# A change to a kernel

A Trainium2 kernel in raw Bass. Each change is traced through the code before it is run; then its result is given, and at the end why.

## The inputs

From the reference program:

~~~python
D_MODEL = 1024
BATCH = 1
SEQ = 128
DEPTH = 1
DEC_BATCH = 1
DEC_SEQ = 1024
PAST_LEN = 128
GRID_W = 64
POS_BASE = 10000.0
EPS = 1e-6
N_MOD = 6
N_DIR = 2
D_MIX = D_MODEL
D_ML = D_MIX // 2
N_ML_HEADS = 4
ML_HEAD = D_ML // N_ML_HEADS
ML_CHUNK = 64
N_GATE = N_DIR * 2 * N_ML_HEADS
D_RG = D_MIX - D_ML
N_RG_BLOCKS = 8
RG_BLOCK = D_RG // N_RG_BLOCKS
RG_C = 8.0
CONV_W = 4
CONV_PAD_LEFT = 2
D_IN = 4 * D_ML + N_GATE + 2 * D_RG
N_EXPERTS = 64
TOP_K = 8
N_GROUPS = 8
TOPK_GROUPS = 4
D_EXPERT = 256
D_SHARED = 256
ROUTED_SCALE = 2.5
MOE_BLOCK = 128
kernel_name = 'hybrid_mlstm_rglru_moe_diffusion_step'
~~~

The reference program's inputs, by name, type and shape:

~~~text
x_prompt: float32 [1, 128, 1024]
x_sample: float32 [1, 1024, 1024]
c: float32 [1, 1024]
state_mlstm_C: float32 [1, 1, 2, 4, 128, 128]
state_mlstm_n: float32 [1, 1, 2, 4, 128]
state_mlstm_m: float32 [1, 1, 2, 4]
state_rglru_h: float32 [1, 1, 2, 512]
c_ctx: float32 [1024]
w_ada: float32 [1, 1024, 6144]
b_ada: float32 [1, 6144]
norm1: float32 [1, 1024]
w_in: float32 [1, 1024, 3088]
mlstm_gate_bias: float32 [1, 2, 2, 4]
mlstm_norm: float32 [1, 512]
rg_conv_w: float32 [1, 4, 512]
rg_conv_b: float32 [1, 512]
rg_wa: float32 [1, 2, 8, 64, 64]
rg_ba: float32 [1, 2, 512]
rg_wx: float32 [1, 2, 8, 64, 64]
rg_bx: float32 [1, 2, 512]
rg_lambda: float32 [1, 2, 512]
rg_norm: float32 [1, 512]
w_out: float32 [1, 1024, 1024]
norm2: float32 [1, 1024]
router_w: float32 [1, 1024, 64]
router_bias: float32 [1, 64]
exp_w1: float32 [1, 64, 1024, 256]
exp_w3: float32 [1, 64, 1024, 256]
exp_w2: float32 [1, 64, 256, 1024]
shared_w1: float32 [1, 1024, 256]
shared_w3: float32 [1, 1024, 256]
shared_w2: float32 [1, 256, 1024]
norm_final: float32 [1024]
~~~

## The kernel

This version passes the check below. Parts that the changes do not touch are left out, as marked.

~~~python
from contextlib import ExitStack
import concourse.bass as bass
from concourse import mybir
F32 = mybir.dt.float32
BF16 = mybir.dt.bfloat16
F32R = mybir.dt.float32r
I32 = mybir.dt.int32
ALU = mybir.AluOpType
ACT = mybir.ActivationFunctionType
AX = mybir.AxisListType.X
P = 128
D = 1024
KT = D // P
NCTX, NLAT = 128, 1024
N = NCTX + NLAT
NT = N // P
SPANS = [(0, NCTX), (NCTX, 512), (NCTX + 512, 512)]
SEGS = [(0, NCTX), (NCTX, NLAT)]
# ... lines 19 to 21 left out
RT = DRG // P
# ... lines 23 to 26 left out
NE, NGRP, DE = 64, 8, 256
NX = NE + 1
TABLE = 160
NCOL = NT * NX
NSH = NT
WSLOT = 3
# ... lines 33 to 42 left out
C_TOK = C_ONE + P
C_BLK = C_TOK + NT
# ... lines 45 to 51 stand in the diff
    c = np.zeros((P, C_END), np.float32)
    c[:, C_ID:C_ID + P] = np.eye(P)
    c[:, C_TRI:C_TRI + P] = p[:, None] < p[None, :]
    c[:, C_IOTA:C_IOTA + P] = p[None, :]
    c[:, C_NEGF:C_NEGF + P] = np.where(p[:, None] <= p[None, :], 0.0, -BIG)
    c[:, C_NEGB:C_NEGB + P] = np.where(p[:, None] >= p[None, :], 0.0, -BIG)
# ... lines 58 to 62 left out
    c[:, C_COL:C_COL + NE] = NT * np.arange(NE, dtype=np.float32)[None, :] + 1.0
# ... lines 64 to 66 left out
    quarter = D // 4
    omega = (1.0 / (10000.0 ** (np.arange(quarter, dtype=np.float32) / np.float32(quarter)))).astype(np.float32)
    ra = np.arange(NLAT // 64, dtype=np.float32)[:, None] * omega
# ... lines 70 to 78 stand in the diff
class Steps:
    def __init__(self, sem):
        self.sem, self.n = sem, 0
# ... lines 82 to 128 left out
def newton_rsqrt(link, eng, x, y, t, steps=4):
# ... lines 130 to 147 left out
def stage_norm1(nc, a, m):
    with ExitStack() as ctx:
        sb = lambda name, shape, dt=F32: ctx.enter_context(nc.sbuf_tensor(name, shape, dt))
        sem = lambda name: ctx.enter_context(nc.semaphore(name))
# ... lines 152 to 224 left out
        def _(pool):
# ... lines 226 to 228 left out
            for dst, src in small[1:]:
                pool.dma_start(dst, src, allow_slow_non_contiguous=True).then_inc(m.ld, 16)
# ... lines 231 to 296 left out
        def _(act):
# ... lines 298 to 304 left out
            def root(t):
# ... lines 306 to 310 left out
                act.activation(rs[:, t:t + 1], ss[:, t:t + 1], ACT.Sqrt, scale=1.0 / D, bias=m.epsc).then_inc(x_root, 1)
# ... lines 312 to 318 left out
            for kind, t in seq:
                if kind == "mod":
                    bank = ring.drain()
                    act.activation(mrow[t][:, 0:256], bank[0:2, 0:256], ACT.Copy).then_inc(mod_row, 1)
                    act.wait_ge(mod_row, t + 1)
                    ring.drained(act.activation(mrow[t][:, 256:512], bank[32:34, 0:256], ACT.Copy))
# ... lines 325 to 341 left out
        def _(dve):
# ... lines 343 to 350 left out
            def position(t):
                dve.wait_ge(s_x[group[t]], 16 * len(GROUP[group[t]]))
                if t == 0:
                    dve.sem_inc(x_pos, 1)
# ... lines 355 to 366 left out
            def modulation_columns(half):
                dve.wait_ge(cols_in, 2 * (half + 1))
                ks = slice(4 * half, 4 * half + 4)
                part = [col_banks[half][:, 8 * j:8 * (j + 1)].rearrange("p (k s) -> p k s", s=2) for j in (2 * half, 2 * half + 1)]
# ... lines 371 to 393 left out
def stage_rglru(nc, a, o, m):
    with ExitStack() as ctx:
        sb = lambda name, shape, dt=F32: ctx.enter_context(nc.sbuf_tensor(name, shape, dt))
        sem = lambda name: ctx.enter_context(nc.semaphore(name))
# ... lines 398 to 400 left out
        aa, (tr, ti), hb = m.rms, m.gt, m.hb
        rows = sb("rows", [P, 2, N])
# ... lines 403 to 423 left out
        s_win, s_rgw, s_out = m.s_win, m.s_rgw, sem("st_rg")
# ... lines 425 to 433 left out
        block = ctx.enter_context(nc.Block())
# ... lines 435 to 441 stand in the diff
                sp.dma_start(wg[g % NW][:, :, :], w_in[:, :, groups[g]:groups[g] + 256]).then_inc(s_win[g % NW], 16)
            sp.wait_ge(row_d, 4)
            sp.dma_start(o[4][0, 0].rearrange("d h -> h d"), mfin[:, :], allow_slow_non_contiguous=True).then_inc(s_out, 16)
            sp.wait_ge(dir_done, 2 * RT)
            for d in range(2):
                sp.dma_start(feat(o[5][0, 0, d]), fin[:, d, :], allow_slow_non_contiguous=True).then_inc(s_out, 16)
            sp.wait_ge(s_out, 48)
            sp.wait_ge(m.s_table, 16)
        @block.gpsimd
        def _(pool):
            pool.memset(xrp[:, :], 0.0).then_inc(zeroed, 1)
            pool.memset(rows[:, :, :], 0.0).then_inc(zeroed, 1)
# ... lines 454 to 478 left out
        def _(pe):
# ... lines 480 to 487 left out
            def xr(i):
                pe.wait_ge(s_win[i // 2], 16)
                project(i // 2, (i % 2) * P)
                if i % 2:
                    pe.wait_ge(full, ring.n)
                    pe.sem_inc(win_used, 1)
            def gr(i):
# ... lines 495 to 497 left out
                if i == 1:
                    pe.wait_ge(full, ring.n)
                    pe.sem_inc(win_used, 1)
# ... lines 501 to 560 left out
        def _(act):
# ... lines 562 to 566 left out
            def xr(i):
# ... lines 568 to 571 left out
                for t0, nt in SPANS:
                    bank = ring.drain()
                    s = 0 if t0 < NCTX else 1
                    at = starts[s] + 2 + (t0 - SEGS[s][0])
                    ring.drained(act.activation(xrp[:, at:at + nt], bank[:, 0:nt], ACT.Copy))
            def exp_rows(q):
                if q < 3:
                    src = mx[:, :, :] if q == 2 else rows[32 * (q + 1):32 * (q + 1) + H, :, :]
                    act.activation(rows[32 * (q + 1):32 * (q + 1) + H, :, :], src, ACT.Exp, scale=-1.0 if q == 2 else 1.0).then_inc(row_a, 1)
                if q == 2:
                    act.activation(dec[:, :, :], dec[:, :, :], ACT.Exp).then_inc(row_a, 1)
            def gr(i, beside=None):
                for j, (t0, nt) in enumerate(SPANS):
# ... lines 585 to 587 left out
                    ring.drained(act.activation(m.yT[:, i, t0:t0 + nt], bank[:, 0:nt], ACT.Copy))
            def modulation_out(n):
# ... lines 590 to 593 left out
                for q in range(2):
                    act.activation(row[:, :, q, :], MODB[n % 2][32 * q:32 * q + 2, 0:2 * P].rearrange("s (h c) -> s h c", h=2),
                                   ACT.Copy).then_inc(mod_out, 1)
# ... lines 597 to 605 left out
            for i in range(RT):
                for d in range(2):
                    for k in range(2):
                        if k == 0 and (i or d):
                            act.wait_ge(dir_done, 2 * i + d)
                        for t0, nt in SPANS:
                            bank = ring.drain()
                            dst = (tr, ti)[k]
# ... lines 614 to 616 left out
                    hl = hlam[:, d * RT + i:d * RT + i + 1]
# ... lines 618 to 647 left out
        def _(dve):
# ... lines 649 to 686 left out
            def rg_dir(i, d):
# ... lines 688 to 696 left out
                dst = hb[:, :] if d else y
# ... lines 698 to 754 left out
def stage_mlstm(nc, a, o, m):
    with ExitStack() as ctx:
        sb = lambda name, shape, dt=F32: ctx.enter_context(nc.sbuf_tensor(name, shape, dt))
        sem = lambda name: ctx.enter_context(nc.semaphore(name))
# ... lines 759 to 762 left out
        S = sb("S", [P, 2, 2, H, P + 1])
# ... lines 764 to 774 left out
        w_used, s_state, s_out, pset = sem("win_used3"), sem("ld_state"), sem("st_state"), sem("ones_set")
# ... lines 776 to 783 left out
        NP, NG = len(PARTS), len(PARTS) * NSPAN
        loads = [QC] + PARTS * NSPAN + [OC, OC + 256]
        O_AT = 1 + NG
        at = lambda name, shape, offset: nc.alloc_sbuf_tensor_at(name, shape, F32R, offset=offset)
# ... lines 788 to 827 left out
        def _(sp):
            for g, c0 in enumerate(loads):
# ... lines 830 to 834 left out
            sp.wait_ge(w_used, NG)
            for d in range(2):
# ... lines 837 to 842 stand in the diff
                sp.dma_start(o[3][0, 0, d].rearrange("h (d o) -> d h o", o=1), S[:, 0, d, :, P:P + 1],
                             allow_slow_non_contiguous=True).then_inc(s_out, 16)
            sp.wait_ge(full, half_job(BEFORE_W_OUT))
            sp.dma_start(m.hnT[:, :, 0:D], a["w_out"][0].rearrange("(k p) n -> p k n", p=P)).then_inc(m.s_wo, 16)
            sp.wait_ge(full, half_job(len(HALF_TILES) - 1))
            for j, part in enumerate((2, 3, 4)):
                for i in range(2):
                    sp.dma_start(wg[j][:, :, :].rearrange("p k n -> p (k n)")[:, i * D:(i + 1) * D],
                                 m.mods[i:i + 1, part * D:(part + 1) * D].to_broadcast([P, D])).then_inc(m.s_mods, 16)
# ... lines 852 to 854 left out
            sp.dma_start(m.n2row[:, :], a["norm2"].to_broadcast([P, D])).then_inc(m.s_in, 16)
            sp.dma_start(m.rw[:, :, :], a["router_w"][0].rearrange("(k p) n -> p k n", p=P)).then_inc(m.s_in, 16)
            sp.dma_start(m.rt.rbias, a["router_bias"].to_broadcast([P, NE])).then_inc(m.s_in, 16)
            sp.wait_ge(s_out, 64)
# ... lines 859 to 874 left out
        def _(pe):
            ring = Ring(pe, m.ring, full, free)
            def used():
                pe.wait_ge(full, ring.n)
                pe.sem_inc(w_used, 1)
# ... lines 880 to 973 left out
        def _(act):
# ... lines 975 to 985 left out
            def head_rows(dst, scale, h, t0, nt):
                bank = ring.drain()
                ring.drained(act.activation(dst[:, h, t0:t0 + nt], bank[:, 0:nt], ACT.Copy, scale=scale))
            def part_high(i):
# ... lines 990 to 992 left out
                act.activation(w_hi[i % 2], buf(1 + i)[:, :, :], ACT.Copy).then_inc(g_high, 1)
            def high(s, k):
                if s == 0:
                    act.wait_ge(gelu_out, k // 3 + 1)
                elif k < KT - 1:
                    act.wait_ge(x_used, (KT - 1) * (s - 1) + k + 1)
                else:
                    act.wait_ge(w_used, NP * s + 1)
                act.activation(span_high(k), span_raw(s, k), ACT.Copy).then_inc(x_high, 1)
            def part_out(i, c):
                s, at = i // NP, i % NP
# ... lines 1004 to 1084 left out
        def _(dve):
# ... lines 1086 to 1130 left out
            for n in range(-1, U + 2):
# ... lines 1132 to 1171 left out
                if n - 2 in place:
                    k, c = place[n - 2], units[n - 2][1]
                    hb = hbuf[:, c, :, :]
# ... lines 1175 to 1187 left out
        mm = pe.matmul(m.banks[2 + 2 * (t % 2) + half][:, :], m.yT[:, k, t * P:(t + 1) * P], m.wo[:, k, half * 512:(half + 1) * 512],
                       start=(k == 0), stop=(k == KT - 1))
# ... lines 1190 to 1194 left out
        for j, room in enumerate(left):
# ... lines 1196 to 1204 left out
    r.maskb, r.before = ([take(NE, BF16) for _ in range(2)] for _ in range(2))
# ... lines 1206 to 1257 left out
def stage_route(nc, a, m):
    with ExitStack() as ctx:
        sb = lambda name, shape, dt=F32: ctx.enter_context(nc.sbuf_tensor(name, shape, dt))
        sem = lambda name: ctx.enter_context(nc.semaphore(name))
# ... lines 1262 to 1265 left out
        hT = [sb(f"hT4_{j}", [P, KT, P]) for j in range(2)]
# ... lines 1267 to 1272 left out
        s_x2, s_hn = m.s_x2, m.s_hn
        x2_new, x2_sq, x2_root, hn_new, picked = (sem(n) for n in ("x2_new", "x2_sq", "x2_root", "hn2_new", "picked"))
        block = ctx.enter_context(nc.Block())
        @block.sync
        def _(sp):
            def load_x(t):
                if t >= 2:
                    sp.wait_ge(hn_new, t - 1)
                    sp.wait_ge(s_x2[t % 2], 16 * (t // 2))
                sp.dma_start(x[t % 2][:, :], m.x1[t * P:(t + 1) * P, :]).then_inc(s_x[t % 2], 16)
            def store(t):
                rows = slice(t * P, (t + 1) * P)
                sp.wait_ge(x2_new, t + 1)
                sp.dma_start(m.x2[rows, :], x[t % 2][:, :]).then_inc(s_x2[t % 2], 16)
                sp.wait_ge(hn_new, t + 1)
                sp.dma_start(m.hn2[rows, :], hn[t % 2][:, :]).then_inc(s_hn[t % 2], 16)
# ... lines 1289 to 1293 left out
            for e in range(2):
                for half, part in enumerate(up_parts(a, e)):
                    sp.dma_start(m.w13[:, e, half, :, :], part).then_inc(m.s_w[e], 16)
            store(NT - 1)
        @block.gpsimd
        def _(pool):
            slot_rows = m.table.rearrange("p c w -> (p c) w")
            for t in range(NT - 3):
# ... lines 1302 to 1305 left out
                if t == 3:
                    for b in range(2):
                        pool.wait_ge(s_hn[b], 16)
                        pool.dma_start(m.xg[b][:, :], m.hn2[b * P:(b + 1) * P, :]).then_inc(m.gathered[b], 16)
# ... lines 1310 to 1347 left out
        def _(act):
            ring = Ring(act, m.ring, full, free)
            def place_out(t):
# ... lines 1351 to 1353 left out
                ring.drained(act.activation(r.rank[t % 2], bank[:, 0:NE], ACT.Copy))
            for t in range(NT):
# ... lines 1356 to 1360 left out
                act.activation(rs[:, t:t + 1], ss[:, t:t + 1], ACT.Sqrt, scale=1.0 / D, bias=m.epsc).then_inc(x2_root, 1)
                for half in range(2):
                    bank = ring.drain()
                    ring.drained(act.activation(hT[t % 2][:, 4 * half:4 * half + 4, :],
# ... lines 1365 to 1372 left out
        def _(dve):
# ... lines 1374 to 1412 left out
            def slots(t):
# ... lines 1414 to 1421 left out
            for t in range(NT):
                if t + 1 < NT:
                    residual(t + 1)
                if t >= 2:
                    slots(t - 2)
# ... lines 1427 to 1429 left out
def stage_experts(nc, a, o, m):
    with ExitStack() as ctx:
        sb = lambda name, shape, dt=F32: ctx.enter_context(nc.sbuf_tensor(name, shape, dt))
        sem = lambda name: ctx.enter_context(nc.semaphore(name))
        w13 = m.w13
        at_wup = [next_address(nc)]
# ... lines 1436 to 1449 stand in the diff
        ROOTS = [(0, 3), (3, 6), (6, 8), (8, 9)]
        idx_g, idx_s = ([sb(f"idx_{n}{j}", [P, 1], I32) for j in range(2)] for n in "gs")
        y = [sb(f"y{j}", [P, D]) for j in range(2)]
        assert next_address(nc) <= m.at_xg
        b_turn, b_up, b_h, b_down = m.banks[1:3], m.banks[3:5], m.banks[5], m.banks[6:8]
        s_w, s_w2 = m.s_w, [sem(f"ld_w2_{j}") for j in range(WSLOT)]
        s_entry, slotted, s_slots = m.s_entry, m.slotted, sem("ld_slots")
# ... lines 1457 to 1469 stand in the diff
        wd = a["exp_w2"][0].rearrange("e (p j) n -> e p j n", j=2)
        w_high, w_low, xt_low = (sem(n) for n in ("w_high", "w_low", "xT_low"))
        HALVES = [slice(0, 1), slice(1, 2)]
        def batch_of(t):
            return [t0 <= t < t1 for t0, t1 in YPARTS].index(True)
# ... lines 1475 to 1477 left out
        def pairs(eng):
# ... lines 1479 to 1484 stand in the diff
            return entry(eng, bass.ds(q, 1), NE, 1)
        def column(eng, q):
            return entry(eng, bass.ds(q + 2 * P, 1), NCOL - 1)
        @block.sync
        def _(sp):
            def up_weights(e, r=None):
                slot = e % WSLOT
                if r is not None:
                    x = bass.ds(r * WSLOT + (e - 1), 1)
# ... lines 1494 to 1496 left out
                for half in range(2):
                    sp.dma_start(w13[:, slot, half, :, :], parts[half]).then_inc(s_w[slot], 16)
            def down_weights(e, r=None):
# ... lines 1500 to 1505 left out
                sp.dma_start(w2[:, e % WSLOT, :, :], p2).then_inc(s_w2[e % WSLOT], 16)
            def ends(e, r=None):
                if r is None and e == 0:
                    return NSH
                at = 4 * P + e - 1
                return entry(sp, slice(at, at + 1) if r is None else bass.ds(r * WSLOT + at, 1), TABLE, 1) + NSH
            def issue_up(e, r=None):
# ... lines 1513 to 1519 stand in the diff
                sp.sem_inc(w_ready, 1)
            def down_landed(e, n):
                sp.wait_ge(s_w2[e % WSLOT], 16 * n)
                sp.sem_inc(w2_ready, 1)
# ... lines 1524 to 1555 left out
            def late(j):
# ... lines 1557 to 1562 left out
                sp.dma_start(m.late[:, j, :], src).then_inc(m.s_late, 16)
            for j in range(2):
                sp.wait_ge(m.s_x2[j], 16 * ((NT + 1 - j) // 2))
            for e in (NE - 2, NE - 1):
                sp.wait_ge(w_low, 2 * ends(e))
                for j in range(4):
                    late(4 * (e % WSLOT) + j)
            sp.wait_ge(w_low, pairs(sp) * 4 + 2 * (NSH + 2))
            for j in range(4):
# ... lines 1572 to 1580 stand in the diff
                pool.wait_ge(s, value)
                pool.sem_inc(pool_step, 1)
            def tokens(q, dst):
                c = column(pool, q)
                pool.tensor_copy(dst[:, :], m.slots[:, bass.ds(c, 1), 0:1].rearrange("p c w -> p (c w)")).then_inc(listed, 1)
            def rows_of(b):
                j = b % 2
                pool.wait_ge(m.s_hn[j], 16 * (b // 2 + 1))
                if b >= 2:
                    hold(gathered[j], (b // 2) * 16)
                    hold(turned, b - 1)
                pool.dma_start(xg[j][:, :], m.hn2[b * P:(b + 1) * P, :]).then_inc(gathered[j], 16)
            def list_rows(q, j, loads):
                hold(gathered[j], loads * 16)
                tokens(q, idx_g[j])
            def gather(q, j, step):
                hold(listed, step)
                hold(turned, q + (NSH - 1))
# ... lines 1599 to 1622 stand in the diff
            entries_out(NT - 2)
            for b in range(NSH):
# ... lines 1625 to 1631 left out
                if b == 3:
                    entries_out(NT - 1)
                    for j in range(2):
                        pool.wait_ge(s_entry[j], 128 * ((NT + 1 - j) // 2))
                    pool.dma_start(m.slots, m.table).then_inc(s_slots, 16)
# ... lines 1637 to 1660 stand in the diff
                pe.wait_ge(gathered[j], (b // 2) * 16 + 16)
                if not (isinstance(b, int) and b < 2):
                    pe.wait_ge(xt_low, b)
                for k in range(KT):
                    mm = pe.transpose(banks[k // 4][:, (k % 4) * P:(k % 4 + 1) * P], xg[j][:, k:D:KT], m.ident)
                mm.then_inc(turned, 1)
            def up(b, j):
                pe.wait_ge(w_high, 2 * (b + 1))
# ... lines 1669 to 1674 left out
                for k in range(KT):
                    for i, (x, w) in enumerate(((xh, wh), (xh, wl), (xl, wh))):
# ... lines 1677 to 1679 left out
            def turn_h(b, j):
                pe.wait_ge(h_done, b + 2)
# ... lines 1682 to 1704 stand in the diff
                pe.matmul(b_tail[:, 0:NE], m.rt.trib, m.rt.maskb[t % 2], start=True, stop=False)
                pe.matmul(b_tail[:, 0:NE], m.rt.onesb, m.rt.before[t % 2], start=False, stop=True).then_inc(tail_pe, 1)
# ... lines 1707 to 1712 left out
            pe.sem_inc(ht_out, 1)
            turn(0, 0)
            turn(1, 1, b_down)
            up(0, 0)
            for b in range(NSH):
# ... lines 1718 to 1724 stand in the diff
                    turn_blocks()
            pe.wait_ge(tail_act, TAB)
            n = pairs(pe)
            with pe.Fori(0, n) as r:
                for u in range(2):
                    b, j = r * 2 + (u + NSH), (u + NSH) % 2
# ... lines 1731 to 1739 stand in the diff
                act.wait_ge(turned, b + 1)
                if not (isinstance(b, int) and b < 2):
                    act.wait_ge(up_done, b - 1)
                act.activation(xT[j][0][:, 0:4, :], banks[0][:, :].rearrange("p (k n) -> p k n", k=4), ACT.Copy)
                act.activation(xT[j][0][:, 4:8, :], banks[1][:, :].rearrange("p (k n) -> p k n", k=4), ACT.Copy).then_inc(xt_ready, 1)
            def silu(b, j):
                act.wait_ge(up_done, b + 1)
                if not (isinstance(b, int) and b < 2):
                    act.wait_ge(h_done, b)
# ... lines 1749 to 1767 stand in the diff
                act.activation(m.rt.cnt, b_tail[:, NE:2 * NE], ACT.Copy).then_inc(tail_act, 1)
            def blocks_out():
                act.wait_ge(tail_pe, 3)
                act.activation(m.tab[:, 0:4 * P], b_tail[0:1, 0:4 * P], ACT.Copy).then_inc(tail_act, 1)
                act.wait_ge(tail_act, TAB)
# ... lines 1773 to 1791 stand in the diff
                    blocks_out()
            n = pairs(act)
# ... lines 1794 to 1806 stand in the diff
                    if t >= 1:
                        act.wait_ge(x_sq, t)
                    act.activation(sq6[:, :], x3[t], ACT.Square, accum_out=ss6[:, t:t + 1]).then_inc(x_sq, 1)
                act.wait_ge(x_sq, t1)
                act.activation(rs6[:, t0:t1], ss6[:, t0:t1], ACT.Sqrt, scale=1.0 / D, bias=m.epsc).then_inc(rooted, 1)
        @block.vector
        def _(dve):
            link = Chain(dve, m.dve_steps)
            def hidden(b, j, q=None):
                dve.wait_ge(act_done, b + 1)
                if not (isinstance(b, int) and b < 2):
                    dve.wait_ge(ht_out, b)
                if q is None:
                    weight = m.ones[:, 0:1]
# ... lines 1821 to 1835 stand in the diff
                    dve.wait_ge(up_done, b - 1)
                for i in range(2):
                    ins = dve.tensor_tensor(xT[j][1][:, 4 * i:4 * i + 4, :], banks[i][:, :].rearrange("p (k n) -> p k n", k=4),
                                            xT[j][0][:, 4 * i:4 * i + 4, :].bitcast(F32), ALU.subtract)
# ... lines 1840 to 1846 left out
            def slots(t):
# ... lines 1848 to 1851 left out
            def count_blocks():
# ... lines 1853 to 1861 left out
                for j in range(2):
                    at = m.cst[:, C_BLK + j:C_BLK + j + 1]
# ... lines 1864 to 1872 left out
            dve.sem_inc(h_done, 1)
            low(0, 0)
            x_low(0, 0)
            x_low(1, 1, b_down)
            slots(NT - 2)
            low(1, 1)
            hidden(0, 0)
# ... lines 1880 to 1886 stand in the diff
                x_low(b + 2, b % 2)
# ... lines 1888 to 1891 left out
                if b == 3:
                    slots(NT - 1)
            n = pairs(dve)
# ... lines 1895 to 1906 stand in the diff
                c = slice(*ROOTS[i])
                dve.wait_ge(rooted, i + 1)
                link(dve.reciprocal(rs6[:, c], rs6[:, c]))
            def result(t):
                dve.scalar_tensor_tensor(x3[t], x3[t], rs6[:, t:t + 1], nfrow, ALU.mult, ALU.mult).then_inc(y_new, 1)
# ... lines 1912 to 1936 left out
OUTPUTS = [(1, NCTX, D), (1, NLAT, D), (1, 1, 2, H, P, P), (1, 1, 2, H, P), (1, 1, 2, H), (1, 1, 2, DRG)]
def program(nc, a, o):
    m = Bag()
    with ExitStack() as ctx:
        sb = lambda name, shape, dt=F32: ctx.enter_context(nc.sbuf_tensor(name, shape, dt))
# ... lines 1942 to 1948 stand in the diff
        m.ident, m.tri, m.iota = m.cst[:, C_ID:C_ID + P], m.cst[:, C_TRI:C_TRI + P], m.cst[:, C_IOTA:C_IOTA + P]
        m.neg = [m.cst[:, C_NEGF:C_NEGF + P], m.cst[:, C_NEGB:C_NEGB + P]]
# ... lines 1951 to 1956 left out
        m.s_wo, m.s_mods, m.s_in, m.mixed = sem("ld_wo"), sem("ld_mod_rows"), sem("ld_route"), sem("mixed")
# ... lines 1958 to 1963 stand in the diff
        m.spare = shared
        m.mn = shared[0:H, :].rearrange("p (d n) -> p d n", d=2)
        m.slots = shared[:, 0:2 * NCOL].bitcast(I32).rearrange("p (c w) -> p c w", w=2)
        m.table = nc.dram_tensor("slot_table", (P, NCOL, 2), I32, kind="Internal").ap()
        m.s_table = sem("st_table")
        m.tab = sb("tab", [1, 4 * P + NE + 4], I32)
        m.at_big = next_address(nc)
        big = sb("big", [P, KT * N + RT * 4 * P + KT * 256])
        m.hnT = big[:, 0:KT * N].rearrange("p (k n) -> p k n", k=KT)
# ... lines 1973 to 1976 left out
        m.late = big[:, 0:WSLOT * 2 * KT * DE].rearrange("p (t n) -> p t n", n=D)
        m.s_w = [sem(f"ld_w{j}") for j in range(WSLOT)]
        m.s_entry, m.slotted = [sem(f"st_entry{j}") for j in range(2)], sem("slotted")
        m.rt = route_tiles(big[:, KT * N:KT * N + RT * 4 * P], shared[:, 2 * NCOL:2 * N])
        with ExitStack() as mixer:
# ... lines 1982 to 1991 left out
            with ExitStack() as proj:
# ... lines 1993 to 1999 left out
                with ExitStack() as mid:
                    m.hbuf = mid.enter_context(nc.sbuf_tensor("hbuf", [P, NT, H, P], F32))
                    flat = m.hbuf[:, :, :, :].rearrange("p c h e -> p (c h e)")
                    at = lambda name, shape, offset: nc.alloc_sbuf_tensor_at(name, shape, F32, offset=m.at_hbuf + offset)
# ... lines 2004 to 2008 left out
                rows = [w[:, :, :].rearrange("p k n -> p (k n)")[:, j * D:(j + 1) * D] for w in m.wg for j in range(2)]
# ... lines 2010 to 2013 left out
def kernel(**inputs):
# ... lines 2015 to 2018 left out
    consts, pos_row, pos_col = shape_constants()
    data = {name: np.ascontiguousarray(inputs[name]) for name in INPUTS}
    data.update(consts=consts, pos_row=pos_row, pos_col=pos_col)
# ... lines 2022 to 2029 left out
~~~

## The check

Each version is built for the chip and then run in the instruction-level simulator with its race detector on. The run must end, and the outputs must be finite and agree with the reference within bounds. A version can fail by a data race, a semaphore race, a deadlock, NaN or inf, wrong values, a read of memory that it has not written, or a refusal by the build. The simulator fills memory that was never written with NaN and refuses most reads of bytes that still belong to an earlier tile. The race detector takes semaphore waits and drains, with what follows from them, as order. Queue order serves between TensorE's matmuls and transposes, except in the row-tile case below; on another engine it does not order a compute instruction's write after an earlier compute instruction's read, whatever the distance. It also counts as data races, when nothing orders them, two engines on one PSUM bank and 32-partition quadrant, reads included; two matmuls from different row tiles of one tiling mode into one bank and quadrant; and two Pool instructions in which different Q7 cores both read or both write the same 16 partitions, the cores being counted from each operand's start partition. A wait on an engine's compute instruction covers its earlier compute instructions. Most reads of SBUF or PSUM bytes last written under another tensor's name are refused, padding included.

## Change 1, to the kernel above

~~~diff
--- before.py
+++ after.py
@@ -45,7 +45,8 @@
 C_EPS = C_BLK + 2
 C_COL = C_EPS + 1
 C_TAB = C_COL + NE
-C_END = C_TAB + 2 * NCOL
+C_ZERO = C_TAB + 2 * NCOL
+C_END = C_ZERO + D
 def shape_constants():
     import numpy as np
     p = np.arange(P, dtype=np.float32)
@@ -70,9 +71,9 @@
     ca = np.arange(64, dtype=np.float32)[:, None] * omega
     row = np.concatenate([np.sin(ra), np.cos(ra)], -1).astype(np.float32)
     col = np.concatenate([np.sin(ca), np.cos(ca)], -1).astype(np.float32)
-    slots = c[:, C_TAB:C_END].view(np.int32).reshape(P, NCOL, 2)
+    slots = c[:, C_TAB:C_ZERO].view(np.int32).reshape(P, NCOL, 2)
     slots[:, :, 0] = N + np.arange(P, dtype=np.int32)[:, None]
-    c[:, C_TAB:C_END] = slots.reshape(P, 2 * NCOL).view(np.float32)
+    c[:, C_TAB:C_ZERO] = slots.reshape(P, 2 * NCOL).view(np.float32)
     return c, row, col
 def next_address(nc):
     return -(-nc.sbuf_base // 32) * 32
@@ -435,7 +436,7 @@
         NJ_TILE = 3 + 12
         @block.sync
         def _(sp):
-            sp.dma_start(m.table, a["consts"][:, C_TAB:C_END].bitcast(I32).rearrange("p (c w) -> p c w", w=2)).then_inc(m.s_table, 16)
+            sp.dma_start(m.table, a["consts"][:, C_TAB:C_ZERO].bitcast(I32).rearrange("p (c w) -> p c w", w=2)).then_inc(m.s_table, 16)
             for g in range(2, 6):
                 if g >= NW:
                     sp.wait_ge(win_used, g - NW + 1)
@@ -837,6 +838,8 @@
                 sp.dma_start(S[:, 1, d, :, 0:P], a["state_mlstm_C"][0, 0, d].rearrange("h d e -> d h e")).then_inc(s_state, 16)
                 sp.dma_start(S[:, 1, d, :, P:P + 1], a["state_mlstm_n"][0, 0, d].rearrange("h (d o) -> d h o", o=1),
                              allow_slow_non_contiguous=True).then_inc(s_state, 16)
+            for t in range(NT):
+                sp.dma_start(m.yacc[1][t * P:(t + 1) * P, :], a["consts"][:, C_ZERO:C_END]).then_inc(m.s_zero, 16)
             sp.wait_ge(unit_done, 2)
             for d in range(2):
                 sp.dma_start(o[2][0, 0, d].rearrange("h d e -> d h e"), S[:, 0, d, :, 0:P]).then_inc(s_out, 16)
@@ -1436,14 +1439,19 @@
         split = lambda j: [sb(f"wup{part}{j}", [P, 2, KT, DE], F32R) for part in "hl"]
         wup = [split(0)]
         w2 = sb("w2", [P, WSLOT, 2, D])
-        hs, hb = [sb(f"hs{j}", [P, DE]) for j in range(2)], [sb(f"hb{j}", [P, DE]) for j in range(2)]
-        hT = sb("hT5", [P, 2, P])
+        w2h, w2l = (sb(f"w2{part}", [P, 2, D], F32R) for part in "hl")
+        spare_rows = [m.at_big + 4 * (WSLOT * 2 * KT * DE + DE * i) for i in range(4)]
+        hs, hb = ([nc.alloc_sbuf_tensor_at(f"{name}{j}", [P, DE], F32, offset=spare_rows[2 * i + j]) for j in range(2)]
+                  for i, name in enumerate(("hs", "hb")))
+        hTh, hTl = (sb(f"hT5{part}", [P, 2, P], F32R) for part in "hl")
         xT = [[sb(f"xT{part}{j}", [P, KT, P], F32R) for part in "hl"] for j in range(2)]
         at_wup.append(next_address(nc))
         wup.append(split(1))
         xg = m.xg
-        tail = lambda name, k: nc.alloc_sbuf_tensor_at(name, [P, D], F32, offset=at_wup[k // 8] + 4 * D * (k % 8))
-        x3, y6, sq6 = [m.late[:, t, :] for t in range(NT)], [tail(f"y6_{t}", t) for t in range(NT)], tail("sq6", NT)
+        room = [at + 4 * D * k for at, n in ((at_wup[0], 8 + 2 * WSLOT), (at_wup[1], 8)) for k in range(n)]
+        tail = lambda name, k: nc.alloc_sbuf_tensor_at(name, [P, D], F32, offset=room[k])
+        x3, y6, sq6 = [m.late[:, t, :] for t in range(NT)], [tail(f"y6_{t}", t) for t in range(NT)], tail("sq6", 2 * NT)
+        y7 = [tail(f"y7_{t}", NT + t) for t in range(NT)]
         gate6, nfrow = [m.late[:, NT + s, :] for s in range(2)], m.late[:, NT + 2, :]
         ss6, rs6 = sb("ss6", [P, NT]), sb("rs6", [P, NT])
         YPARTS = [(0, 1), (1, 3), (3, 6), (6, 9)]
@@ -1457,13 +1465,15 @@
         tail_pe, tail_act, tail_dve = (sem(n) for n in ("places_summed", "places_copied", "tile_chosen"))
         TAB = 3
         b_tail = m.banks[0]
-        w2_ready = sem("down_weights_in")
+        w2_ready, w2_high, down_low_parts = (sem(n) for n in ("down_weights_in", "w2_high", "down_low_parts"))
         w_ready, listed, turned, xt_ready, up_done, act_done, h_done = (sem(n) for n in (
             "weights_in", "list_copied", "turned", "xT_ready", "up_done", "silu_done", "h_ready"))
-        ht_out, ht_ready, down_done, y_act, scattered, scatter_done, pool_step = (sem(n) for n in (
-            "h_turned", "hT_ready", "down_done", "y_copied", "scattered", "scatter_done", "pool_step"))
+        ht_out, ht_ready, down_done, y_act, pool_step = (sem(n) for n in (
+            "h_turned", "hT_ready", "down_done", "y_copied", "pool_step"))
+        y_out = [sem(f"y_sent{j}") for j in range(2)]
         gathered = m.gathered
-        s_y, s_out = [sem(f"ld_y6_{j}") for j in range(4)], sem("st_y")
+        s_out, s_sum = sem("st_y"), sem("sum_y6")
+        s_y = [sem(f"ld_y6_{j}") for j in range(4)]
         x_new, x_sq, y_new, rooted = (sem(n) for n in ("x3_new", "x3_sq", "y_new", "rooted"))
         w1 = a["exp_w1"][0].rearrange("e (p k) n -> e p k n", k=KT)
         w3 = a["exp_w3"][0].rearrange("e (p k) n -> e p k n", k=KT)
@@ -1479,6 +1489,8 @@
             return eng.value_load(m.tab[0:1, 4 * P + NE:4 * P + NE + 1], min_val=1, max_val=TABLE // 2)
         def raw13(slot, half):
             return w13[:, bass.ds(slot, 1), half, :, :].rearrange("p s w k n -> p (s w) (k n)")
+        def raw2(slot, i):
+            return w2[:, bass.ds(slot, 1), i, :].rearrange("p s n -> p (s n)")
         def part13(w, half):
             return w[:, half, :, :].rearrange("p w k n -> p w (k n)")
         def expert(eng, q):
@@ -1513,7 +1525,7 @@
                 sp.wait_ge(w_low, 2 * ends(e - WSLOT, r))
                 up_weights(e, r)
             def issue_down(e, r=None):
-                sp.wait_ge(down_done, ends(e - WSLOT, r))
+                sp.wait_ge(down_low_parts, 3 * ends(e - WSLOT, r) - 1)
                 down_weights(e, r)
             def up_landed(e, n):
                 sp.wait_ge(s_w[e % WSLOT], 32 * n)
@@ -1572,9 +1584,17 @@
                 late(4 * (NE % WSLOT) + j)
             n = pairs(sp)
             sp.wait_ge(up_done, n * 2 + (NSH + 1))
-            sp.wait_ge(scattered, n * 32 + (NSH + 1) * 16)
+            sp.wait_ge(y_out[0], n * 16 + 16 * ((NSH + 1) // 2))
+            for j, rows in enumerate((y6, y7)):
+                if j == 1:
+                    sp.wait_ge(y_out[1], n * 16 + 16 * ((NSH + 1) // 2))
+                for t in range(NT):
+                    sp.dma_start(rows[t][:, :], m.yacc[j][t * P:(t + 1) * P, :]).then_inc(s_y[batch_of(t)], 16)
             for t in range(NT):
-                sp.dma_start(y6[t][:, :], m.yacc[t * P:(t + 1) * P, :]).then_inc(s_y[batch_of(t)], 16)
+                sp.wait_ge(y_new, t + 1)
+                dst = o[0][0] if t == 0 else o[1][0, (t - 1) * P:t * P, :]
+                sp.dma_start(dst, x3[t]).then_inc(s_out, 16)
+            sp.wait_ge(s_out, 16 * NT)
         @block.gpsimd
         def _(pool):
             def hold(s, value):
@@ -1599,24 +1619,18 @@
                 pool.indirect_dma_start(xg[j][:, :], None, m.hn2, bass.IndirectOffsetOnAxis(ap=idx_g[j][:, :], axis=0),
                                         bounds_check=N - 1, oob_is_err=False).then_inc(gathered[j], 16)
             def store(b):
-                if b >= 1:
-                    hold(scattered, b * 16)
-                    pool.sem_inc(scatter_done, 1)
                 hold(y_act, b + 2)
-                pool.dma_start(m.yacc[b * P:(b + 1) * P, :], y[b % 2][:, :]).then_inc(scattered, 16)
+                pool.dma_start(m.yacc[0][b * P:(b + 1) * P, :], y[b % 2][:, :]).then_inc(y_out[b % 2], 16)
             def scatter(q, j):
-                hold(scattered, (q + NSH) * 16)
-                pool.sem_inc(scatter_done, 1)
                 hold(y_act, q + (NSH + 2))
-                pool.indirect_dma_start(m.yacc, bass.IndirectOffsetOnAxis(ap=idx_s[j][:, :], axis=0), y[j][:, :], None,
-                                        compute_op=ALU.add, bounds_check=N - 1, oob_is_err=False).then_inc(scattered, 16)
+                pool.indirect_dma_start(m.yacc[j], bass.IndirectOffsetOnAxis(ap=idx_s[j][:, :], axis=0), y[j][:, :], None,
+                                        compute_op=ALU.add, bounds_check=N - 1, oob_is_err=False).then_inc(y_out[j], 16)
             def entries_out(t):
                 pool.wait_ge(slotted, t + 1)
                 slot_rows = m.table.rearrange("p c w -> (p c) w")
                 for c in range(8):
                     pool.indirect_dma_start(slot_rows, bass.IndirectOffsetOnAxis(ap=m.rt.at_slot[t % 2][:, c:c + 1], axis=0),
                                             m.rt.entries[t % 2][:, c, :], None).then_inc(s_entry[t % 2], 16)
-            pool.sem_inc(scatter_done, 2)
             rows_of(2)
             entries_out(NT - 3)
             rows_of(3)
@@ -1637,24 +1651,28 @@
                 if b + 5 == NSH:
                     pool.wait_ge(tail_act, TAB)
                     pool.wait_ge(s_slots, 16)
+            pool.wait_ge(m.s_zero, 16 * NT)
             n = pairs(pool)
             with pool.Fori(0, n) as r:
                 for u in range(2):
                     j = (NSH + u) % 2
                     list_rows(r * 2 + (u + 4), j, r + (NSH + 4 + u) // 2)
+                    hold(y_out[j], r * 16 + 16 * ((NSH + u) // 2))
                     tokens(r * 2 + u, idx_s[j])
                     gather(r * 2 + (u + 4), j, (r * 2 + u) * 2 + 6)
                     scatter(r * 2 + u, j)
+            hold(y_out[NSH % 2], n * 16 + 16 * (NSH // 2))
             tokens(n * 2, idx_s[NSH % 2])
             hold(listed, n * 4 + 5)
             scatter(n * 2, NSH % 2)
             hold(gathered[0], n * 16 + 16 * ((NSH + 5) // 2))
             hold(gathered[1], n * 16 + 16 * ((NSH + 4) // 2))
-            for t in range(NT):
-                pool.wait_ge(y_new, t + 1)
-                dst = o[0][0] if t == 0 else o[1][0, (t - 1) * P:t * P, :]
-                pool.dma_start(dst, x3[t]).then_inc(s_out, 16)
-            pool.wait_ge(s_out, 16 * NT)
+            pool.wait_ge(y_out[1], n * 16 + 16 * ((NSH + 1) // 2))
+            for j, (t0, t1) in enumerate(YPARTS):
+                pool.wait_ge(s_y[j], 32 * (t1 - t0))
+                for t in range(t0, t1):
+                    if t >= 1:
+                        pool.tensor_tensor(y6[t][:, :], y6[t][:, :], y7[t][:, :], ALU.add).then_inc(s_sum, 1)
         @block.tensor
         def _(pe):
             def turn(b, j, banks=b_turn):
@@ -1682,23 +1700,19 @@
                 for i in range(2):
                     mm = pe.transpose(b_h[:, i * P:(i + 1) * P], hb[j][:, i:DE:2], m.ident)
                 mm.then_inc(ht_out, 1)
-            def down(b, j, q=None):
-                if q is None:
-                    e, at = 0, slice(0, 1)
-                else:
-                    e = expert(pe, q)
-                    at = bass.ds(e % WSLOT, 1)
-                pe.wait_ge(w2_ready, e + 1)
+            def down(b):
                 pe.wait_ge(ht_ready, b + 1)
+                pe.wait_ge(down_low_parts, 3 * b + 3)
                 pe.wait_ge(y_act, b + 1)
-                if q is None and b == 0:
+                if isinstance(b, int) and b == 0:
                     pe.wait_ge(xt_low, 2)
-                for half in range(2):
-                    for i in range(2):
-                        mm = pe.matmul(b_down[half][:, :], hT[:, i, :],
-                                       w2[:, at, i, half * 512:(half + 1) * 512].rearrange("p s n -> p (s n)"),
-                                       start=(i == 0), stop=(i == 1))
-                mm.then_inc(down_done, 1)
+                for i in range(2):
+                    for half in range(2):
+                        cols = slice(half * 512, (half + 1) * 512)
+                        for n, (h, w) in enumerate(((hTh, w2h), (hTh, w2l), (hTl, w2h))):
+                            mm = pe.matmul(b_down[half][:, :], h[:, i, :], w[:, i, cols],
+                                           start=(i == 0 and n == 0), stop=(i == 1 and n == 2))
+                    mm.then_inc(down_done, 1)
             def places():
                 t = NT - 1
                 pe.wait_ge(tail_dve, 1)
@@ -1718,7 +1732,7 @@
                 turn_h(b, b % 2)
                 up(b + 1, (b + 1) % 2)
                 turn(b + 2, b % 2)
-                down(b, b % 2)
+                down(b)
                 if b == 1:
                     places()
                 if b == 3:
@@ -1731,9 +1745,9 @@
                     turn_h(b, j)
                     up(r * 2 + (u + NSH + 1), 1 - j)
                     turn(r * 2 + (u + NSH + 2), j)
-                    down(b, j, r * 2 + u)
+                    down(b)
             turn_h(n * 2 + NSH, NSH % 2)
-            down(n * 2 + NSH, NSH % 2, n * 2)
+            down(n * 2 + NSH)
         @block.scalar
         def _(act):
             def xt(b, j, banks=b_turn):
@@ -1749,19 +1763,27 @@
                 act.activation(hs[j][:, :], b_up[j][:, 0:DE], ACT.Silu).then_inc(act_done, 1)
             def ht(b):
                 act.wait_ge(ht_out, b + 2)
-                act.activation(hT[:, :, :], b_h[:, 0:DE].rearrange("p (i n) -> p i n", i=2), ACT.Copy).then_inc(ht_ready, 1)
-            def y_half(b, j):
-                act.wait_ge(down_done, b + 1)
-                act.wait_ge(scatter_done, b + 1)
+                act.activation(hTh[:, :, :], b_h[:, 0:DE].rearrange("p (i n) -> p i n", i=2), ACT.Copy).then_inc(ht_ready, 1)
+            def y_half(b, j, sent):
+                act.wait_ge(down_done, 2 * b + 2)
+                if not (isinstance(b, int) and b < 2):
+                    act.wait_ge(y_out[j], sent * 16)
                 act.activation(y[j][:, 0:512], b_down[0][:, :], ACT.Copy)
                 act.activation(y[j][:, 512:1024], b_down[1][:, :], ACT.Copy).then_inc(y_act, 1)
-            def high(b, j, q=None):
+            def high(b, j, q=None, halves=HALVES):
                 e = 0 if q is None else expert(act, q)
                 act.wait_ge(w_ready, e + 1)
                 if not (isinstance(b, int) and b < 2):
                     act.wait_ge(up_done, b - 1)
-                for half in HALVES:
+                for half in halves:
                     act.activation(part13(wup[j][0], half), raw13(e % WSLOT, half), ACT.Copy).then_inc(w_high, 1)
+            def down_high(b, q=None):
+                e = 0 if q is None else expert(act, q)
+                act.wait_ge(w2_ready, e + 1)
+                for i in range(2):
+                    if not (isinstance(b, int) and b < 1):
+                        act.wait_ge(down_done, 2 * b + (i - 1))
+                    act.activation(w2h[:, i, :], raw2(e % WSLOT, i), ACT.Copy).then_inc(w2_high, 1)
             def places_out():
                 act.wait_ge(tail_pe, 2)
                 act.activation(m.rt.rank[(NT - 1) % 2], b_tail[:, 0:NE], ACT.Copy).then_inc(tail_act, 1)
@@ -1773,19 +1795,23 @@
             act.sem_inc(y_act, 1)
             high(0, 0)
             act.wait_ge(m.s_hn[1], 16 * (NT // 2))
+            act.wait_ge(m.s_x2[0], 16 * ((NT + 1) // 2))
+            act.wait_ge(m.s_x2[1], 16 * (NT // 2))
             xt(0, 0)
             xt(1, 1, b_down)
             act.wait_ge(m.s_hn[0], 16 * ((NT + 1) // 2))
-            act.wait_ge(m.s_x2[0], 16 * ((NT + 1) // 2))
-            act.wait_ge(m.s_x2[1], 16 * (NT // 2))
             high(1, 1)
             silu(0, 0)
             for b in range(NSH):
+                q = b + 2 - NSH if b + 2 >= NSH else None
+                high(b + 2, b % 2, q, HALVES[0:1])
                 ht(b)
-                high(b + 2, b % 2, b + 2 - NSH if b + 2 >= NSH else None)
+                down_high(b)
+                high(b + 2, b % 2, q, HALVES[1:2])
+                if b >= 1:
+                    y_half(b - 1, (b - 1) % 2, (b - 1) // 2)
                 silu(b + 1, (b + 1) % 2)
                 xt(b + 2, b % 2)
-                y_half(b, b % 2)
                 if b == 1:
                     places_out()
                 if b == 3:
@@ -1794,13 +1820,17 @@
             with act.Fori(0, n) as r:
                 for u in range(2):
                     b, j = r * 2 + (u + NSH), (u + NSH) % 2
+                    high(r * 2 + (u + NSH + 2), j, r * 2 + (u + 2), HALVES[0:1])
                     ht(b)
-                    high(r * 2 + (u + NSH + 2), j, r * 2 + (u + 2))
+                    down_high(b, r * 2 + u)
+                    high(r * 2 + (u + NSH + 2), j, r * 2 + (u + 2), HALVES[1:2])
+                    y_half(r * 2 + (u + NSH - 1), 1 - j, r + (u + NSH - 1) // 2)
                     silu(r * 2 + (u + NSH + 1), 1 - j)
                     xt(r * 2 + (u + NSH + 2), j)
-                    y_half(b, j)
+            down_high(n * 2 + NSH, n * 2)
             ht(n * 2 + NSH)
-            y_half(n * 2 + NSH, NSH % 2)
+            y_half(n * 2 + (NSH - 1), 1 - NSH % 2, n + (NSH - 1) // 2)
+            y_half(n * 2 + NSH, NSH % 2, n + NSH // 2)
             for i, (t0, t1) in enumerate(ROOTS):
                 for t in range(t0, t1):
                     act.wait_ge(x_new, t + 1)
@@ -1821,15 +1851,24 @@
                 else:
                     weight = m.slots[:, bass.ds(column(dve, q), 1), 1:2].rearrange("p c w -> p (c w)").bitcast(F32)
                 dve.scalar_tensor_tensor(hb[j][:, :], hs[j][:, :], weight, b_up[j][:, DE:2 * DE], ALU.mult, ALU.mult).then_inc(h_done, 1)
-            def low(b, j, q=None):
+            def low(b, j, q=None, halves=HALVES):
                 e = 0 if q is None else expert(dve, q)
                 dve.wait_ge(w_ready, e + 1)
                 if not (isinstance(b, int) and b < 2):
                     dve.wait_ge(up_done, b - 1)
-                for i, half in enumerate(HALVES):
-                    dve.wait_ge(w_high, 2 * b + (i + 1))
+                for half in halves:
+                    dve.wait_ge(w_high, 2 * b + half.stop)
                     dve.tensor_tensor(part13(wup[j][1], half), raw13(e % WSLOT, half),
                                       part13(wup[j][0], half).bitcast(F32), ALU.subtract).then_inc(w_low, 1)
+            def down_low(b, q=None):
+                e = 0 if q is None else expert(dve, q)
+                for i in range(2):
+                    dve.wait_ge(w2_high, 2 * b + (i + 1))
+                    dve.tensor_tensor(w2l[:, i, :], raw2(e % WSLOT, i), w2h[:, i, :].bitcast(F32), ALU.subtract).then_inc(down_low_parts, 1)
+            def h_low(b):
+                dve.wait_ge(ht_ready, b + 1)
+                dve.tensor_tensor(hTl[:, :, :], b_h[:, 0:DE].rearrange("p (i n) -> p i n", i=2), hTh[:, :, :].bitcast(F32),
+                                  ALU.subtract).then_inc(down_low_parts, 1)
             def x_low(b, j, banks=b_turn):
                 dve.wait_ge(xt_ready, b + 1)
                 if not (isinstance(b, int) and b < 2):
@@ -1880,7 +1919,11 @@
             for b in range(NSH):
                 if b + 2 == NSH:
                     dve.wait_ge(tail_act, TAB)
-                low(b + 2, b % 2, b + 2 - NSH if b + 2 >= NSH else None)
+                q = b + 2 - NSH if b + 2 >= NSH else None
+                low(b + 2, b % 2, q, HALVES[0:1])
+                down_low(b)
+                h_low(b)
+                low(b + 2, b % 2, q, HALVES[1:2])
                 if b + 1 == NSH:
                     dve.wait_ge(s_slots, 16)
                 hidden(b + 1, (b + 1) % 2, 0 if b + 1 == NSH else None)
@@ -1895,12 +1938,20 @@
             with dve.Fori(0, n) as k:
                 for u in range(2):
                     j = (u + NSH) % 2
-                    low(k * 2 + (u + NSH + 2), j, k * 2 + (u + 2))
+                    low(k * 2 + (u + NSH + 2), j, k * 2 + (u + 2), HALVES[0:1])
+                    down_low(k * 2 + (u + NSH), k * 2 + u)
+                    h_low(k * 2 + (u + NSH))
+                    low(k * 2 + (u + NSH + 2), j, k * 2 + (u + 2), HALVES[1:2])
                     hidden(k * 2 + (u + NSH + 1), 1 - j, k * 2 + (u + 1))
                     x_low(k * 2 + (u + NSH + 2), j)
+            down_low(n * 2 + NSH, n * 2)
+            h_low(n * 2 + NSH)
             def add(t):
-                t0, t1 = YPARTS[batch_of(t)]
-                dve.wait_ge(s_y[batch_of(t)], 16 * (t1 - t0))
+                if t == 0:
+                    dve.wait_ge(s_y[0], 32)
+                    link(dve.tensor_tensor(y6[0][:, :], y6[0][:, :], y7[0][:, :], ALU.add))
+                else:
+                    dve.wait_ge(s_sum, t)
                 link(dve.tensor_tensor(y6[t][:, :], y6[t][:, :], gate6[min(t, 1)], ALU.mult))
                 dve.tensor_tensor(x3[t], x3[t], y6[t][:, :], ALU.add).then_inc(x_new, 1)
             def root(i):
@@ -1942,7 +1993,8 @@
         sem = lambda name: ctx.enter_context(nc.semaphore(name))
         dram = lambda name, shape: nc.dram_tensor(name, shape, F32, kind="Internal").ap()
         m.mods, m.x1, m.x2 = dram("mods_scratch", (2, 6 * D)), dram("x1_scratch", (N, D)), dram("x2_scratch", (N, D))
-        m.hn2, m.yacc = dram("hn2_scratch", (N, D)), dram("yacc_scratch", (N, D))
+        m.hn2 = dram("hn2_scratch", (N, D))
+        m.yacc = [dram(f"yacc_scratch{j}", (N, D)) for j in range(2)]
         m.banks = [ctx.enter_context(nc.psum_tensor(f"bank{j}", [P, 512], F32)) for j in range(8)]
         m.ring = m.banks[0:2]
         m.cst = sb("cst", [P, C_TAB])
@@ -1958,6 +2010,7 @@
         m.s_x = [sem(f"ld_x2_{j}") for j in range(2)]
         m.s_x2, m.s_hn = [sem(f"st_x2_{j}") for j in range(2)], [sem(f"st_hn2_{j}") for j in range(2)]
         m.gathered = [sem(f"gathered{j}") for j in range(2)]
+        m.s_zero = sem("st_zero")
         m.at_xg = (nc.sbuf_usable_end - 8 * D) // 32 * 32
         m.xg = [nc.alloc_sbuf_tensor_at(f"xg{j}", [P, D], F32, offset=m.at_xg + 4 * D * j) for j in range(2)]
         shared = sb("shared", [P, 2 * N])
~~~

### Trace

1. The hunks, in order.
- `C_ZERO`: `consts` gains D zero columns. The table source slice now ends at `C_ZERO`.
- stage_mlstm: nine DMAs zero `m.yacc[1]` on `m.s_zero`.
- Buffers: `w2h`, `w2l`, `hTh`, `hTl` are new. `hs`/`hb` move to the tail of `big`. `y6`, `y7`, `sq6` are placed through `room`.
- Semaphores: `w2_high`, `down_low_parts`, `y_out[2]`, `s_sum` are new; `scattered` and `scatter_done` go.
- SP: `issue_down` has a new wait, the final loads come from two accumulators, and output stores move here from Pool.
- Pool: scatters go to `yacc[j]`, and sums `y6+y7` are added.
- PE: `down` does 12 F32R matmuls with two `down_done` increments.
- ACT: `high` is split, `down_high` is added, `y_half` comes one block later.
- DVE: `low` is split, `down_low` and `h_low` are added, `add` changes.

2. Zero block. The zeros occupy `C_ZERO:C_END`, width 1024. The table slice keeps 2*NCOL columns, and `m.cst` is still C_TAB wide. Nine DMAs give 144. Pool waits `16 * NT` = 144 before the first scatter, so only the full sum is used. `yacc[0]` is fully written by nine stores of 128 rows.

3. Overlay geometry. `wup[0]` is two tensors of 16 KiB, or 8 rows of 4 KiB. `w2` is 3*2*4 KiB = 6 rows, matching `8 + 2 * WSLOT` = 14. `y6_0..7` lie in `wup[0]`; `y6_8` and `y7_0..4` in `w2`; `y7_5..8` and `sq6` (k = 14..18) in `wup[1]`. `big` has 9216+2048+2048 = 13312 words. The spare rows start at 12288 and take 4*256 = 1024, ending exactly at 13312, beyond `m.late`. `hs` and `hb` are each written whole by `silu` and `hidden` before they are read.

4. Space. Growth is 16 KiB for the w2 halves and 1 KiB for the second hT, less 4 KiB. Known bytes: wup 65536, w2 24576, halves 16384, hT 2048, xT 16384, y 8192, big 53248, shared 9216, tab about 2320, xg 8192, for 206096. The constants need at least 844 columns, 3376 bytes: 209472 against about 212,800. About 3.3 KB is left for statistics and indices, but lines 33 to 42 and other allocations are left out. The total cannot be closed; a fit is possible.

5. PE `down(b)`. It waits `ht_ready` b+1, `down_low_parts` 3b+3 and `y_act` b+1. `down_low` gives 2 per block and `h_low` 1, so block 0 needs 3 and block 9 needs 30. Per bank, start falls only at i=0, n=0 and stop at i=1, n=2. Two halves use two banks, so neither start clears the other's bits. Both operands are F32R, written as F32R by ACT or DVE.

6. Are `w2h`/`w2l` overwritten while PE reads them? `down_high(b)` part i waits `2 * b + (i - 1)`. For b=1 that is 1 and 2: the i=0 and i=1 groups of `down(0)`. For b=9 it is 17 and 18. `w2l` part i waits `w2_high` 2b+i+1, which carries the same order. Both parts stay ordered.

7. hT and bank 5. `ht(b)` waits `ht_out` b+2, from `turn_h(b)`, which PE issues after `down(b-1)`; this protects `hTh` and `hTl`. `h_low` reads `b_h` after `ht_ready`, so no ACT read runs beside it. `turn_h(b+1)` waits `h_done` b+3, from `hidden(b+1)`, behind `h_low(b)` on DVE. That wait closes the bank.

8. Reuse of weight slots. With B blocks ended, the last `down_low` brings the count to 3(B-1)+2 = 3B-1, the value in `issue_down`. For B=9 it is 26. DVE had waited `w2_high`, so ACT's read is covered too.

9. ACT `y_half`. In iteration b it handles b-1, raising `y_act` to b+1, which `down(b)` needs. `y[j]` reuse: b=2 waits `y_out[0]` 16; loop r=0, u=0 handles block 8 at 4*16 = 64 after stores 0,2,4,6; u=1 handles block 9 at 64 after 1,3,5,7. At the end blocks 2n+8 and 2n+9 wait 16(n+4) each. Each `y_out[j]` has one transfer in flight at a time, so no partial counts mix.

10. Accumulator order. At r=0, u=0, Pool holds `y_out[1]` 64, then scatters to `yacc[1]`. At u=1 it holds `y_out[0]` 80, then scatters to `yacc[0]`; all nine stores have landed, since the earlier hold covered the odd ones. A middle trip r holds 64+16r and 80+16r, exactly the previous transfer. The same holds free `idx_s[j]`. The last one holds 16n+64, and both totals become 16n+80. The Trainium skill's DMA page demands a completion wait between accumulating DMAs on the same bytes, and these holds supply it.

11. Does the delayed `y_half` block Pool? `scatter(q)` needs ACT iteration q+10 to reach `y_half(q+9)`. PE's `turn(q+12)` uses the gather from Pool iteration q-1, and Pool issues gather q+13 before `scatter(q)`. For ACT's `down_high(b)`, `down(b-1)` needs only `y_half(b-2)`. At the tail, `down_high(2n+9)` waits for `down(2n+8)`, which needs `y_act` 2n+9 from the loop's last `y_half(2n+7)`. No cycle appears there.

12. SP's expert order. ACT now needs `w_ready` for block b+2 before `ht(b)`. If SP put an `issue_down` that needs block b before that landing, it would hang. Lines 1524 to 1555 are left out. With one block per expert, `issue_down(x)` for x=e(b+2) needs only through block b-1, already done. This remains an open risk.

13. Final loads of y6. They wait only `y_out[0]`, through block 2n+8. For `wup[0]`, the earlier `w_low` wait is 4n+22 = 2(2n+11), covering `low(2n+10)` and its high parts, and `up_done` 2n+10 covers PE. Odd stores into `yacc[0]` are covered through Pool's hold before a `yacc[0]` scatter (n ≥ 1).

14. Can `y6_8` overwrite `w2` while DVE runs `down_low(2n+9)`? Nothing printed orders those two; ACT's `down_high(2n+9)` is earlier than the counted `y_half(2n+8)`. `y6_8` is row 8: slot 0, i=0. The final block's expert is 64 when expert 64 has blocks, or if padding is clamped there, and 64 % 3 = 1. DVE then reads slot 1, disjoint bytes. The `y7` loads wait `y_out[1]` 16n+80, after all w2 work.

15. Tail sums. Each batch receives y6 and y7 loads: 32 per tile, matching Pool's full wait. Pool sums t=1..8 and DVE waits `s_sum` t; DVE sums t=0 after 32. All operands are SBUF, so GPSIMD is legal. SP stores each `x3[t]` after `y_new` t+1 and waits for 144.

16. Weighing. No printed line gives a certain failure. Leftover risks are the SBUF total, the hidden SP order, and extra `value_load` registers. The riskiest new access is `y6_8` over `w2` slot 0, closed for a last expert of 64 by `bass.ds(slot, 1)` with slot 1; accumulation itself is closed by `hold(y_out[j], ...)`. The forecast is a pass.

Verdict before the run: it passes the check (chance of passing: 70 in 100).

### Result

The version passed the check. It also gave the right result on a Trainium2 chip.

## Why change 1 passed

A near version failed with a data race:

~~~text
RaceCondition: Single-core race (core 0)
WRITE(xTh0) without proper synchronization with prior op READ(x2_0_641) that updates st_x2_0 to 80, but this WRITE only waited on st_x2_0 >= 64. The prior op is SDMA packets on HWDGE queue of SP (qSPDynamicHW) engines 0,1,2,3,4,5,6,7,8,9,10,11,12,13,14,15 (#108 on engine 0).
Prior Instruction I-5642 :  SP DMACopy wait:S[x2_new]>=9 out=[dt.float32@x2_scratch_set+1048576:[[1024, 128], [1, 1024]]] in=[dt.float32@x2_0_641_set:[[1024, 128], [1, 1024]]] queue=qSPDynamicHW mode=Copy oob_is_err=True cce_op=AluOpType.bypass single_packet=False ant_dge_precooked=True  update:S[st_x2_0]+=16
[cut]
~~~

From that version to this one (the hunks that bear on the fault; 13 others are left out):

~~~diff
--- before.py
+++ after.py
@@ -1791,9 +1796,9 @@
             high(0, 0)
             act.wait_ge(m.s_hn[1], 16 * (NT // 2))
+            act.wait_ge(m.s_x2[0], 16 * ((NT + 1) // 2))
+            act.wait_ge(m.s_x2[1], 16 * (NT // 2))
             xt(0, 0)
             xt(1, 1, b_down)
             act.wait_ge(m.s_hn[0], 16 * ((NT + 1) // 2))
-            act.wait_ge(m.s_x2[0], 16 * ((NT + 1) // 2))
-            act.wait_ge(m.s_x2[1], 16 * (NT // 2))
             high(1, 1)
             silu(0, 0)
~~~

The fragile place is the address of `xT`. Dropping `hs`, `hb` and `hT5` (5 KiB) and adding `w2h`, `w2l`, `hTh`, `hTl` (18 KiB) before it moves `xT` up 13 KiB. Its first half-buffer then shares bytes with stage_route's `x` tile. The near run shows the overlap: `WRITE(xTh0)` against `READ(x2_0_641)`, the SP store waiting `x2_new`>=9, which takes `st_x2_0` to 80 while the write had only 64.

That read is `store(NT - 1)` of the ninth tile. In the near version ACT ran `xt(0, 0)` and `xt(1, 1, b_down)` before `act.wait_ge(m.s_x2[0], 16 * ((NT + 1) // 2))`, which is the wait for 80. Here that wait and the one for 64 on `m.s_x2[1]` stand before `xt(0, 0)`. DVE's `x_low` follows through `xt_ready`.

The kernel before the change also had the waits after both `xt` calls. Its lower `xT` address likely kept it off this tile; the stage_route allocations are partly left out. The deciding rule comes from the message: a compute engine's write needs a wait that covers the earlier DMA read. The DMA page agrees that only the full increment marks completion.

The trace in hindsight. Outcome right, but the deciding place was never examined. Step 1 does not list the moved `m.s_x2` waits on ACT. Step 4 counts the growth but only as space, never as a shift of `xT` over stage_route's tiles. Step 16 calls `y6_8` over `w2` slot 0 the riskiest access; the near run points to `xTh0`.

The pass settles the SBUF fit of step 4, the SP order of step 12 (resting on left-out lines) and the registers of step 16. Step 14's slot 1 rests on a guess about the last block's expert; no run with other routing is shown.

To carry over. When a change adds or removes SBUF tensors ahead of others, list every tensor whose address shifts, find which earlier-stage tiles it now covers, and check that its first writer is ordered after the full count of any DMA still reading them, unless that writer is itself a later DMA packet in the same ring as the read.
